# A change to a kernel

A Trainium2 kernel in raw Bass for eight cores. Each change is traced through the code before it is run; then its result is given, and at the end why.

## The inputs

From the reference program:

~~~python
D_MODEL = 2048
BATCH = 1
SEQ = 512
DEPTH = 1
DEC_BATCH = 8
DEC_SEQ = 16
PAST_LEN = 1024
CHUNK = 64
HEAD_DIM = 128
H_FOX = 8
H_BAND = 8
W_FOX = H_FOX * HEAD_DIM
W_BAND = H_BAND * HEAD_DIM
LEFT_CHUNKS = 8
BAND_CHUNKS = LEFT_CHUNKS + 1
BAND_WINDOW = LEFT_CHUNKS * CHUNK
REL_MAX = 128
Q_BLOCK = 128
N_KEYS = 128
N_EXPERTS = N_KEYS * N_KEYS
PEER_HEADS = 8
PEER_TOPK = 16
PEER_QDIM = 256
PEER_HALF = PEER_QDIM // 2
PEER_BLOCK = 128
EPS = 1e-6
FORGET_BIAS = 3.0
ADA_SCALE = 0.5
C_IN = 3 * W_FOX + H_FOX + 3 * W_BAND + 2 * D_MODEL
kernel_name = 'fox_band_peer_adaln_streaming_step'
_drawn_inputs = setup_inputs
def setup_inputs(seed: int = 0) -> dict:
    key = jax.random.key(seed)
    ks = jax.random.split(key, 24)
    nrm = lambda k, shape, s: jax.random.normal(k, shape, jnp.float32) * s
    band_len = min(BAND_WINDOW, PAST_LEN)
    return {
        'x_prompt': nrm(ks[0], (BATCH, SEQ, D_MODEL), 1.0),
        'x_sample': nrm(ks[1], (DEC_BATCH, DEC_SEQ, D_MODEL), 1.0),
        'c_prompt': nrm(ks[2], (BATCH, D_MODEL), 1.0),
        'c_sample': nrm(ks[3], (DEC_BATCH, D_MODEL), 1.0),
        'cache_fox_k': nrm(ks[4], (DEPTH, DEC_BATCH, PAST_LEN, H_FOX, HEAD_DIM), 1.0),
        'cache_fox_v': nrm(ks[5], (DEPTH, DEC_BATCH, PAST_LEN, H_FOX, HEAD_DIM), 1.0),
        'cache_fox_logf': jax.nn.log_sigmoid(FORGET_BIAS + nrm(ks[6], (DEPTH, DEC_BATCH, PAST_LEN, H_FOX), 1.0)),
        'cache_band_k': nrm(ks[7], (DEPTH, DEC_BATCH, band_len, H_BAND, HEAD_DIM), 1.0),
        'cache_band_v': nrm(ks[8], (DEPTH, DEC_BATCH, band_len, H_BAND, HEAD_DIM), 1.0),
        'w_ada': nrm(ks[9], (DEPTH, D_MODEL, 6 * D_MODEL), ADA_SCALE * D_MODEL ** -0.5),
        'b_ada': nrm(ks[10], (DEPTH, 6 * D_MODEL), 0.01),
        'norm_mix': 1.0 + nrm(ks[11], (DEPTH, D_MODEL), 0.01),
        'norm_ffn': 1.0 + nrm(ks[12], (DEPTH, D_MODEL), 0.01),
        'w_in': nrm(ks[13], (DEPTH, D_MODEL, C_IN), D_MODEL ** -0.5),
        'b_forget': FORGET_BIAS + nrm(ks[14], (DEPTH, H_FOX), 0.5),
        'rel_bias': nrm(ks[15], (DEPTH, H_BAND, 2 * REL_MAX + 1), 0.5),
        'w_branch_fox': nrm(ks[16], (DEPTH, W_FOX, D_MODEL), W_FOX ** -0.5),
        'w_branch_band': nrm(ks[17], (DEPTH, W_BAND, D_MODEL), W_BAND ** -0.5),
        'w_out': nrm(ks[18], (DEPTH, D_MODEL, D_MODEL), D_MODEL ** -0.5),
        'w_query': nrm(ks[19], (DEPTH, D_MODEL, PEER_HEADS * PEER_QDIM), D_MODEL ** -0.5),
        'sub_keys': nrm(ks[20], (DEPTH, PEER_HEADS, 2, N_KEYS, PEER_HALF), PEER_HALF ** -0.5),
        'expert_u': nrm(ks[21], (DEPTH, N_EXPERTS, D_MODEL), D_MODEL ** -0.5),
        'expert_v': nrm(ks[22], (DEPTH, N_EXPERTS, D_MODEL), 1.0),
        'norm_final': 1.0 + nrm(ks[23], (D_MODEL,), 0.01),
    }
def setup_inputs(seed=0):
    import zlib
    import numpy as np
    out = dict(_drawn_inputs(seed))
    spreads = {}
    factors = {'cache_fox_logf': 13.344,
     'cache_band_k': 2.686,
     'norm_mix': 5.972,
     'norm_ffn': 11.108,
     'rel_bias': 2.801,
     'norm_final': 33.128}
    for name, (base, spread) in spreads.items():
        noise = np.random.default_rng([zlib.crc32(name.encode()), seed]).standard_normal(out[name].shape)
        drawn = base * np.exp(spread * noise) if base else spread * noise
        out[name] = __import__('jax').numpy.asarray(drawn.astype(out[name].dtype))
    for name, factor in factors.items():
        out[name] = (out[name] * factor).astype(out[name].dtype)
    return out
~~~

## The kernel

This version passes the check below. Parts that the changes do not touch are left out, as marked.

~~~python
from contextlib import ExitStack
import numpy as np
import concourse.bass as bass
from concourse import mybir
F32 = mybir.dt.float32
F32R = mybir.dt.float32r
U32 = mybir.dt.uint32
ALU = mybir.AluOpType
ACT = mybir.ActivationFunctionType
AX = mybir.AxisListType
P = 128
CORES = 8
D = 2048
DC = D // P
TP = 512
NB, TS = 8, 16
CH = TP // CORES
OWN = TS + CH
T = TS + TP
# ... lines 20 to 26 left out
WIDE = 512
NBLK = D // WIDE
# ... lines 29 to 35 left out
ADA_FIRST = 2 * NBLK
ADA_LATE = ADA_BLOCKS - 2
ADA_ORDER = [half * NBLK + j for j in range(NBLK) for half in (1, 0)] + list(range(ADA_FIRST, ADA_BLOCKS))
CHUNKS = DC // NBLK
PARTS = 4
# ... lines 41 to 46 stand in the diff
class Chip:
    def __init__(self, nc, ctx):
        self.nc, self.ctx = nc, ctx
# ... lines 50 to 55 left out
        self.full_at = []
    def sb(self, name, shape, dt=F32, ctx=None):
        return (ctx or self.ctx).enter_context(self.nc.sbuf_tensor(name, shape, dt))
    def sem(self, name):
        return self.nc.alloc_semaphore(name=name)
# ... lines 61 to 73 left out
    def full_slot(self, dve):
        u = self.emptied
        self.emptied += 1
        dve.wait_ge(*self.full_at[u])
        return self.slot(u)
class WeightStream:
    def __init__(self, c, plan):
        self.c, self.plan = c, plan
        self.raw = c.sb("weight_raw", [P, RAW, TILE])
        self.hi = [c.sb(f"weight_hi{s}", [P, TILE], F32R) for s in range(SPLIT)]
        self.lo = [c.sb(f"weight_lo{s}", [P, TILE], F32R) for s in range(SPLIT)]
        self.loaded = [c.sem(f"weight_loaded{s}") for s in range(RAW)]
        self.rounded = c.sem("weight_rounded")
        self.divided = {who: c.sem(f"weight_divided_{who}") for who in ("pool", "dve")}
        self.split_used, self.whole_used = c.sem("weight_split_used"), c.sem("weight_whole_used")
        self.count = []
        self.cut = []
        seen = {"whole": 0, "split": 0, "pool": 0, "dve": 0}
        for kind, _ in plan:
            both = "whole" if kind == "whole" else "split"
            self.count.append(seen[both])
            self.cut.append(seen[kind])
# ... lines 96 to 103 stand in the diff
            if n >= RAW:
                before = n - RAW
                kind = self.plan[before][0]
                if kind == "whole":
                    sp.wait_ge(self.whole_used, self.count[before] + 1)
                else:
                    sp.wait_ge(self.divided[kind], self.cut[before] + 1)
# ... lines 111 to 145 stand in the diff
    k = {n: c.sb(f"const_{n}", list(inp[n].shape)) for n in names}
    at = 0
# ... lines 148 to 151 left out
class Ada:
    def __init__(self, c, ws, k):
        self.c, self.ws, self.k = c, ws, k
# ... lines 155 to 161 left out
    def multiply_tile(self, pe, n, i):
# ... lines 163 to 171 left out
        mm.then_inc(self.ws.whole_used, 1)
# ... lines 173 to 175 left out
    def copy(self, dve, n):
        dve.wait_ge(self.ws.whole_used, self.last_tile[n] + 1)
        if n >= 2:
            dve.wait_ge(*self.c.full_at[self.turned_slot[n - 2]])
        dve.tensor_copy(self.rows[n % 2][:], self.c.bank(4 + n % 2)).then_inc(self.rows_ready, 1)
    def turn(self, pe, n):
        c = self.c
        a, _ = c.take_slot(pe)
# ... lines 184 to 197 left out
        a, _ = c.full_slot(dve)
# ... lines 199 to 211 left out
    def store(self, act, n, read):
        m = n - ADA_FIRST
        act.wait_ge(self.c.out_read, read)
        act.dma_start(self.dram[m], self.staged[:]).then_inc(self.stored, 16)
# ... lines 216 to 222 stand in the diff
        chunk, at = i * KPT + kk, slice(kk * WIDE, (kk + 1) * WIDE)
        pe.matmul(out, x_hi(chunk), w_hi[:, at], start=(chunk == 0), stop=False, skip_group_check=True)
        pe.matmul(out, x_hi(chunk), w_lo[:, at], start=False, stop=False, skip_group_check=True)
        mm = pe.matmul(out, x_lo(chunk), w_hi[:, at], start=False, stop=(chunk == tiles * KPT - 1), skip_group_check=True)
    mm.then_inc(ws.split_used, 1)
def whole_product(ws, pe, out, x, tiles):
    for i in range(tiles):
        w = ws.next_whole(pe)
        for kk in range(KPT):
            chunk = i * KPT + kk
# ... lines 233 to 239 stand in the diff
        w_hi, w_lo = ws.next_split(pe)
        for kk in range(kt):
            chunk, at = i * kt + kk, slice(kk * P, (kk + 1) * P)
            for j, (w, x) in enumerate(((w_hi, x_hi), (w_hi, x_lo), (w_lo, x_hi))):
                for h in range(2):
# ... lines 245 to 251 stand in the diff
    for e in range(2):
        out = c.take_slot(pe)
        for i in range(CHUNKS):
            chunk, at = j * CHUNKS + i, slice((e * CHUNKS + i) * P, (e * CHUNKS + i + 1) * P)
            for way, (w, x) in enumerate(((w_hi, x_hi), (w_hi, x_lo), (w_lo, x_hi))):
                for h in range(2):
                    mm = pe.matmul(out[h][:, 0:HALF], w[:, at], x[:, chunk, h * HALF:(h + 1) * HALF],
                                   start=(i == 0 and way == 0), stop=(i == CHUNKS - 1 and way == 2))
        if e == 0:
            mm.then_inc(c.out_ready, 1)
# ... lines 262 to 268 stand in the diff
    parts = [(j, u) for j in range(NBLK - 1) for u in range(PARTS)]
    for tile in range(ADA_FIRST * WIDE_TILES):
        n, i = divmod(tile, WIDE_TILES)
        steps.append(("ada", n, i))
        if i == 0 and n:
            steps.append(("ada_turn", n - 1))
# ... lines 275 to 280 left out
    ada = [(n, i) for n in range(ADA_FIRST, ADA_LATE) for i in range(WIDE_TILES)]
    gate = [(g, i) for g in range(2 * NBLK) for i in range(WIDE_TILES)]
    turns, stores = [], []
    def some_ada(count):
# ... lines 285 to 290 left out
        for n, i in ada[:count]:
            steps.append(("ada", n, i))
            if i == WIDE_TILES - 1:
                turns.append(n)
        del ada[:count]
    def some_gate(count):
        for g, i in gate[:count]:
            steps.append(("gate", g, i))
            if i == WIDE_TILES - 1:
                stores.append(("gate_store", g))
# ... lines 301 to 307 stand in the diff
    for p in range(2, 2 * PAIRS):
        for m in range(4):
            steps.append(("kv", p, m))
# ... lines 311 to 317 left out
            if m == 3:
                stores.append(("kv_store", p))
            steps.append((("scores", "turn_v", "turn", "values")[m], p - 1))
# ... lines 321 to 327 stand in the diff
    for step in (("scores", last), ("turn_v", last), ("turn", last), ("s_scores", 1), ("values", last), ("s_vrows", 1),
                 ("s_turn", 1), ("s_values", 1), ("s_back", 1)):
        steps.append(step)
        some_ada(0)
        some_gate(3)
    some_ada(0)
    return steps
# ... lines 335 to 340 stand in the diff
    past = (PAST, BW)
    with ExitStack() as tmp:
        sb = lambda name, shape, dt=F32: c.sb(name, shape, dt, tmp)
        with ExitStack() as before:
            x = c.sb("x_features", [P, DC, T], F32, before)
        xm_hi, xm_lo = (sb(f"xm_{n}", [P, DC, T], F32R) for n in ("hi", "lo"))
        mult = sb("x_mult", [P, DC, 2])
# ... lines 348 to 350 left out
        value = shared[:, 0:4 * T].rearrange("p (b t) -> p b t", t=T)
# ... lines 352 to 366 left out
        rstd = sb("x_rstd", [P, T])
        lg = rstd[0:H, :]
        z, mn, ex = lg, s_prob[0:H, 0:T], s_prob[0:H, T:2 * T]
# ... lines 370 to 372 left out
        (scored, maxed, exped, recip, probed, f_step, f_act, zeroed, past_in, s_bias_in, logf_stored, pad_ready) = (
            c.sem(n) for n in ("scored", "maxed", "exped", "recip", "probed", "forget_step", "forget_act", "q_pad_zeroed",
# ... lines 375 to 382 stand in the diff
        gate_read, gate_full = c.sem("gate_read"), {}
        gate_stored = c.sem("gate_stored")
        bias_in = [c.sem(f"band_bias_in{b}") for b in range(2)]
        kv_stored = [c.sem(f"kv_stored{b}") for b in range(2)]
# ... lines 387 to 412 stand in the diff
                            pool.tensor_tensor(xm_lo[:, i, :], value[:, i % 4, :], xm_hi[:, i, :].bitcast(F32),
                                               ALU.subtract).then_inc(lo_pool, 1)
                    elif step == ("part", NBLK - 1, PARTS - 1):
# ... lines 416 to 421 stand in the diff
                own = lambda buf: lambda i: buf[:, i, 0:OWN]
# ... lines 423 to 429 stand in the diff
                    mm.then_inc(summed, 1)
                c.full_at.append((summed, DC))
                pe.wait_ge(ada.cond_ready, 1)
                for step in steps:
                    name = step[0]
                    if name == "part":
                        j, u = step[1], step[2]
                        if u == 0:
                            pe.wait_ge(lo_pool, (j + 1) * CHUNKS // 2)
                            pe.wait_ge(lo_dve, (j + 1) * CHUNKS // 2)
# ... lines 440 to 472 left out
                    elif name == "gate":
                        g, i = step[1], step[2]
                        if i == 0 and g:
# ... lines 476 to 482 stand in the diff
                            kv_slot[step[1]] = c.filled
                    elif name == "ada":
                        if step[2] == 0 and steps.index(step) > steps.index(("s_scores", 0)):
                            pe.wait_ge(exped, place[("s_scores", 0)] + 1)
                        ada.multiply_tile(pe, step[1], step[2])
# ... lines 488 to 515 left out
                    elif name == "turn":
                        p = step[1]
                        a, _ = c.take_slot(pe)
                        pe.wait_ge(probed, place[("scores", p)] + 1)
# ... lines 520 to 534 left out
                    elif name == "s_scores":
# ... lines 536 to 538 left out
                        pe.wait_ge(ada.rows_ready, sum(s[0] == "ada" for s in steps[:steps.index(step)]) // WIDE_TILES)
# ... lines 540 to 549 left out
                        for j in range(nbk):
                            for odd in range(2):
                                for gh in range(2):
# ... lines 553 to 558 left out
                                    mm.then_inc(ws.whole_used, 1)
# ... lines 560 to 578 left out
                    elif name == "s_turn":
# ... lines 580 to 582 left out
                        pe.wait_ge(probed, place[("s_scores", r)] + 1)
# ... lines 584 to 591 left out
                    elif name == "s_values":
# ... lines 593 to 596 left out
                        for n, t in enumerate([nk, *range(nk)]):
                            tile = v_rows if t == nk else ws.next_whole(pe)
                            for g in range(PAIRS):
                                pair, both = slice(g * PW, (g + 1) * PW), slice(2 * g * HD, 2 * (g + 1) * HD)
                                lhs = s_prob_t[0:TS, nk, pair] if t == nk else s_prob_t[:, t, pair]
                                mm = pe.matmul(a[pair, 0:2 * HD], lhs, tile[:, both], start=(n == 0), stop=(n == nk),
# ... lines 603 to 609 stand in the diff
                        pe.wait_ge(c.out_read, probs["o", step[1]])
                        for odd in range(2):
# ... lines 612 to 614 left out
            @block.scalar
            def _(act):
# ... lines 617 to 639 stand in the diff
                            act.wait_ge(normed_ready, i + 1)
                            if i >= 4:
                                act.wait_ge(*lo_done[i - 4])
                            act.activation(value[:, i % 4, TS:T], x[:, i, TS:T], ACT.Identity, scale=mult[:, i, 0:1],
# ... lines 644 to 649 stand in the diff
                            act.dma_start(bias[:, b, :], inp["band_bias"][b]).then_inc(bias_in[b], 16)
                    elif name == "forget":
# ... lines 652 to 662 left out
                    elif name == "scores":
# ... lines 664 to 666 left out
                        if step[1] == PAIRS - 1:
                            act.wait_ge(exped, i + 1)
                            act.dma_start(k["mask"][:], inp["band_mask"]).then_inc(mask_in, 16)
                        elif PAIRS <= step[1] < 2 * PAIRS - 2:
                            b = step[1] % 2
                            act.dma_start(bias[:, b, :], inp["band_bias"][step[1] - PAIRS + 2]).then_inc(bias_in[b], 16)
                        elif step[1] == 2 * PAIRS - 1:
                            act.dma_start(s_bias[:, 0:L[1]], inp["sample_bias"]).then_inc(s_bias_in, 16)
# ... lines 675 to 687 left out
                act.wait_ge(ada.stored, 16 * (ADA_LATE - ADA_FIRST))
                act.wait_ge(logf_stored, 16)
            @block.vector
            def _(dve):
                def read(op):
                    op.then_inc(c.out_read, 1)
                def softmax(i, scores, p_out):
# ... lines 695 to 697 left out
                    dve.tensor_reduce(stat[:, 0:1], scores, AX.X, ALU.max, negate=True).then_inc(maxed, 1)
                    dve.wait_ge(exped, i + 1)
# ... lines 700 to 705 stand in the diff
                    op = dve.tensor_scalar(rstd[:, h * HALF:(h + 1) * HALF], sums[h][:, 0:HALF], 1.0 / D, EPS,
                                           ALU.mult, ALU.add)
                op.then_inc(var, 1)
                dve.wait_ge(var, 1)
                dve.sem_inc(c.out_read, 1)
# ... lines 711 to 722 stand in the diff
                        group = slice(j * CHUNKS, (j + 1) * CHUNKS)
                        dve.wait_ge(c.out_read, c.emptied)
                        dve.scalar_tensor_tensor(out=mult[:, group, :], in0=ada.features[:, DC + j * CHUNKS:DC + (j + 1) * CHUNKS, :],
                                                 scalar=1.0, in1=k["norm_mix"][:, group].unsqueeze(2).broadcast_to([P, CHUNKS, 2]),
                                                 op0=ALU.add, op1=ALU.mult).then_inc(mult_ready, 1)
                        for i in range(j * CHUNKS, (j + 1) * CHUNKS):
                            dve.wait_ge(affine, i + 1)
                            dve.tensor_copy(xm_hi[:, i, :], value[:, i % 4, :]).then_inc(hi, 1)
                            if i % 2:
                                dve.wait_ge(hi, i + 1)
                                dve.tensor_tensor(xm_lo[:, i, :], value[:, i % 4, :], xm_hi[:, i, :].bitcast(F32),
                                                  ALU.subtract).then_inc(lo_dve, 1)
                    elif name == "part":
                        j, u = step[1], step[2]
                        if j:
                            dve.wait_ge(c.out_read, emptied["part", j - 1, u])
# ... lines 739 to 753 left out
                    elif name == "forget":
# ... lines 755 to 757 left out
                        dve.tensor_scalar(z[:, HALF:T], b[0:H, 0:HALF], k["b_forget"][:], None, ALU.add).then_inc(f_step, 1)
                        dve.wait_ge(f_step, 1)
                        dve.sem_inc(c.out_read, 1)
                        dve.tensor_scalar(mn, z[:], 0.0, None, ALU.min).then_inc(f_step, 1)
# ... lines 762 to 774 stand in the diff
                    elif name == "forget_turn":
                        a, _ = c.full_slot(dve)
# ... lines 777 to 787 left out
                    elif name == "gate" and step[2] == WIDE_TILES - 1:
                        g = step[1]
                        dve.wait_ge(ws.split_used, gate_full[g])
# ... lines 791 to 793 left out
                    elif name == "kv":
# ... lines 795 to 801 left out
                        read(dve.tensor_copy(kv[:, p % 2, m, HALF:T], b[:, 0:HALF]))
                    elif name == "ada" and step[2] == WIDE_TILES - 1:
# ... lines 804 to 809 stand in the diff
                        slot = c.full_slot(dve)
                        for a in range(2):
                            op = dve.tensor_copy(v_tok[:, a].rearrange("p t d -> p (t d)"), slot[a])
                        read(op)
                    elif name == "turn":
                        a, _ = c.full_slot(dve)
                        read(dve.tensor_copy(prob_t[:].rearrange("p t q -> p (t q)"), a))
                    elif name == "values":
# ... lines 818 to 828 stand in the diff
                        dve.tensor_copy(v_rows[:, 0:512], a[0:TS, :])
                        read(dve.tensor_copy(v_rows[:, 512:1024], b[0:TS, :]))
                    elif name == "s_turn":
# ... lines 832 to 849 left out
def third_stage(c, inp, ws, ada, k, y_t, gate_rows, x_own, idx_t, gate_t, x_norm, ada_rows):
    nc = c.nc
    with ExitStack() as tmp:
# ... lines 853 to 856 left out
        part = square[:, 0:2 * WIDE].rearrange("t (b n) -> t b n", n=WIDE)
# ... lines 858 to 877 left out
        sem = {n: c.sem(f"third_{n}") for n in ("gated", "scaled", "x2", "squares", "root", "xn", "modulated", "shifted", "step", "exp", "found")}
        end = len(ws.plan)
        first_query = c.emptied + 2 * NBLK + 2 + NBLK + 2
        def query_slot(eng, n, which):
            u = first_query + 3 * n + which
            eng.wait_ge(*c.full_at[u])
            return c.slot(u)[0]
        ada.late = ada_rows
        with nc.Block() as block:
            @block.sync
            def _(sp):
# ... lines 889 to 891 left out
                sp.dma_start(x_own[:], inp["x_own"]).then_inc(small_in, 16)
                early = ADA_LATE - ADA_FIRST
                sp.dma_start(ada_rows[:, 0:early * WIDE].rearrange("t (n c) -> t n c", c=WIDE),
                             ada.dram[0:early].rearrange("n t c -> t n c")).then_inc(ada_in, 16)
                sp.dma_start(gain[:], inp["norm_ffn"].broadcast_to([OWN, D])).then_inc(small_in, 16)
                sp.dma_start(keys[:], inp["sub_keys"]).then_inc(small_in, 16)
# ... lines 898 to 953 left out
            def _(act):
# ... lines 955 to 962 left out
                act.activation(col[:, 1:2], col[:, 1:2], ACT.Sqrt).then_inc(sem["root"], 1)
# ... lines 964 to 979 left out
            def _(dve):
# ... lines 981 to 989 left out
                for g in range(2 * NBLK):
# ... lines 991 to 995 left out
                    else:
                        dve.tensor_tensor(part[:, g % 2], a[0:OWN, :], sig[:, r, at], ALU.mult).then_inc(sem["scaled"], 1)
# ... lines 998 to 1002 left out
                for n in range(NBLK):
# ... lines 1004 to 1007 left out
                    dve.tensor_tensor(x_own[:, at], x_own[:, at], part[:, n % 2], ALU.add).then_inc(sem["x2"], 1)
                scale_at = slice(2 * D, 3 * D)
                dve.scalar_tensor_tensor(out=gain[:], in0=ada_rows[:, scale_at], scalar=1.0, in1=gain[:],
                                         op0=ALU.add, op1=ALU.mult).then_inc(sem["scaled"], 1)
# ... lines 1012 to 1014 left out
                dve.tensor_scalar(col[:, 1:2], col[:, 0:1], 1.0 / D, EPS, ALU.mult, ALU.add).then_inc(sem["xn"], 1)
                dve.wait_ge(sem["root"], 1)
                dve.reciprocal(col[:, 2:3], col[:, 1:2]).then_inc(sem["xn"], 1)
                dve.wait_ge(sem["xn"], 2)
                for first in range(0, NBLK, 2):
                    blocks = [slice(n * WIDE, (n + 1) * WIDE) for n in (first, first + 1)]
                    for at in blocks:
                        dve.scalar_tensor_tensor(out=x_norm[:, at], in0=x_own[:, at], scalar=col[:, 2:3], in1=gain[:, at],
                                                 op0=ALU.mult, op1=ALU.mult).then_inc(sem["xn"], 1)
# ... lines 1024 to 1030 left out
                    op.then_inc(sem["step"], 1)
                    done[0] += 1
                    dve.wait_ge(sem["step"], done[0])
                def retrieve(n):
# ... lines 1035 to 1072 left out
                    dve.tensor_tensor(best[:, hs], best[:, hs], most[:, hs, :].broadcast_to([OWN, 2, TOPK]),
                                      ALU.subtract).then_inc(sem["shifted"], 1)
# ... lines 1075 to 1085 left out
                dve.scalar_tensor_tensor(out=found[:, 0, :], in0=found[:, 0, :], scalar=float(NKEY), in1=found[:, 1, :],
                                         op0=ALU.mult, op1=ALU.add).then_inc(sem["found"], 1)
# ... lines 1088 to 1092 left out
                dve.tensor_tensor(chosen[:, 2], best[:], total[:, 1].unsqueeze(2).broadcast_to([OWN, H, TOPK]),
                                  ALU.mult).then_inc(sem["found"], 1)
# ... lines 1095 to 1100 left out
def expert_stage(c, inp, ws, ada_rows, k, x_own, idx_t, gate_t, x_norm, y_out):
    nc = c.nc
    with ExitStack() as tmp:
        sb = lambda name, shape, dt=F32: c.sb(name, shape, dt, tmp)
        rows = sb("expert_rows", [P, RING, D])
        x_hi, x_lo = (sb(f"token_{n}", [P, D], F32R) for n in ("hi", "lo"))
# ... lines 1107 to 1115 left out
        (cleared, x_split, picked, spread, dotted, zeroed, gelu, gated, widened, summed, copied, joined, added, done, square_done, root, stored) = (
            c.sem(f"expert_{n}") for n in ("cleared", "x_split", "picked", "spread", "dotted", "zeroed", "gelu", "gated", "widened", "summed",
                                            "copied", "joined", "added", "done", "square", "root", "stored"))
        with nc.Block() as block:
            @block.sync
            def _(sp):
                sp.dma_start(gain, inp["norm_final"].broadcast_to([OWN, D])).then_inc(gain_in, 16)
                for i, half in enumerate((slice(0, D // 2), slice(D // 2, D))):
                    sp.wait_ge(done, 4 + i)
                    sp.dma_start(y_out[:, half], x_norm[:, half]).then_inc(stored, 16)
                sp.wait_ge(stored, 32)
            @block.gpsimd
            def _(pool):
                for buf in (x_hi, x_lo):
                    pool.memset(buf[:].bitcast(F32), 0.0).then_inc(cleared, 1)
                for i in range(2 * OWN):
                    if i >= RING:
# ... lines 1133 to 1135 left out
                        else:
                            pool.wait_ge(summed, before - OWN + 1)
# ... lines 1138 to 1143 left out
            def _(pe):
# ... lines 1145 to 1157 left out
                for t in range(OWN):
# ... lines 1159 to 1165 left out
                    mm.then_inc(summed, 1)
# ... lines 1167 to 1171 left out
            def _(act):
# ... lines 1173 to 1180 left out
                for n in range(NBLK):
                    act.wait_ge(added, n + 1)
                    at = slice(n * WIDE, (n + 1) * WIDE)
                    act.activation(square[:, at], x_own[:, at], ACT.Square, accum_out=col[:, 3 + n:4 + n]).then_inc(square_done, 1)
                act.wait_ge(done, 2)
                act.activation(col[:, 1:2], col[:, 1:2], ACT.Sqrt).then_inc(root, 1)
            @block.vector
            def _(dve):
                dve.wait_ge(x_split, 1)
                dve.tensor_tensor(x_lo[0:OWN, :], x_norm[:], x_hi[0:OWN, :].bitcast(F32), ALU.subtract).then_inc(x_split, 1)
# ... lines 1191 to 1198 left out
                dve.tensor_tensor(weight[:], weight[:], gate_t[:], ALU.mult).then_inc(gated, 1)
# ... lines 1200 to 1206 left out
                dve.wait_ge(summed, OWN)
# ... lines 1208 to 1210 left out
                for n, at in enumerate(blocks):
                    dve.wait_ge(joined, n + 1)
                    dve.tensor_tensor(square[:, at], c.bank(4 + n)[0:OWN, :], ada_rows[:, 3 * D + n * WIDE:3 * D + (n + 1) * WIDE],
                                      ALU.mult).then_inc(copied, 1)
# ... lines 1215 to 1219 left out
                dve.tensor_scalar(col[:, 1:2], col[:, 0:1], 1.0 / D, EPS, ALU.mult, ALU.add).then_inc(done, 1)
                dve.wait_ge(root, 1)
# ... lines 1222 to 1224 left out
                for half in (slice(0, D // 2), slice(D // 2, D)):
                    dve.scalar_tensor_tensor(out=x_norm[:, half], in0=x_own[:, half], scalar=col[:, 2:3], in1=gain[:, half],
                                             op0=ALU.mult, op1=ALU.mult).then_inc(done, 1)
# ... lines 1228 to 1230 left out
def build(nc, inp, proj, logf, y_out):
    with ExitStack() as ctx:
        c = Chip(nc, ctx)
        plan, counts, last_tile, whole = [], {}, {}, 0
        source = {"forget": ("w_forget", "pool"), "query": ("w_query_in", "dve"), "kv": ("w_kv", "pool"),
                  "part": ("w_kv_first", "pool"), "ada": ("w_ada", "whole"), "gate": ("w_gate", "dve")}
        for step in mix_schedule():
# ... lines 1238 to 1242 left out
                plan += [("whole", tiles[i]) for i in range(n)]
                whole += n
                continue
            array, kind = source[step[0]]
            if step[0] == "ada":
                plan.append((kind, inp[array][ADA_ORDER[step[1]] * WIDE_TILES + step[2]]))
                whole += 1
                last_tile[step[1]] = whole - 1
                continue
# ... lines 1252 to 1257 stand in the diff
            whole += inp[array].shape[0]
        for n in range(ADA_LATE, ADA_BLOCKS):
            plan += [("whole", inp["w_ada"][n * WIDE_TILES + i]) for i in range(WIDE_TILES)]
            whole += WIDE_TILES
            last_tile[n] = whole - 1
        k = load_consts(c, inp, CONSTS)
        ws = WeightStream(c, plan)
        ws.mix_from = mix_from
        ada = Ada(c, ws, k)
        ada.last_tile, ada.turned_slot = last_tile, {}
# ... lines 1268 to 1282 left out
def shared_layout(a):
# ... lines 1284 to 1288 left out
    part = {"fq": w_in[:, 0:w], "fk": w_in[:, w:2 * w], "fv": w_in[:, 2 * w:f0], "bq": w_in[:, f1:f1 + w],
# ... lines 1290 to 1334 left out
def core_layout(a, core):
# ... lines 1336 to 1345 left out
    for n, length in (("fox", PAST), ("band", BW)):
        key, val = a[f"cache_{n}_k"][0][core], a[f"cache_{n}_v"][0][core]
        caches[f"{n}_k"] = np.ascontiguousarray(key.reshape(length // 512, 512, 2, 2, 2, HD).transpose(
            0, 4, 2, 5, 3, 1)).reshape(-1, P, TILE)
# ... lines 1350 to 1356 stand in the diff
        "mask": np.concatenate([fox_mask, fox_mask]), "band_mask": np.ascontiguousarray(band_mask),
        "cum_mask": np.ascontiguousarray(cum.reshape(TP // P, P, TP).transpose(1, 0, 2)),
        "band_bias": np.ascontiguousarray(a["rel_bias"][0][:, np.clip(d, -REL, REL) + REL].reshape(PAIRS, P, TP)),
    }
def kernel(**inputs):
# ... lines 1362 to 1367 left out
    inp = {n[3:]: nc.dram_tensor(n, v.shape, mybir.dt.from_np(v.dtype), kind="ExternalInput").ap()
# ... lines 1369 to 1383 left out
~~~

## The check

Each version is built for the chip and then run in the instruction-level simulator with its race detector on. The run must end, and the outputs must be finite and agree with the reference within bounds. A version can fail by a data race, a semaphore race, a deadlock, NaN or inf, wrong values, a read of memory that it has not written, or a refusal by the build. The simulator fills memory that was never written with NaN and refuses most reads of bytes that still belong to an earlier tile. The race detector takes semaphore waits and drains, with what follows from them, as order. Queue order serves between TensorE's matmuls and transposes, except in the row-tile case below; on another engine it does not order a compute instruction's write after an earlier compute instruction's read, whatever the distance. It also counts as data races, when nothing orders them, two engines on one PSUM bank and 32-partition quadrant, reads included; two matmuls from different row tiles of one tiling mode into one bank and quadrant; and two Pool instructions in which different Q7 cores both read or both write the same 16 partitions, the cores being counted from each operand's start partition. A wait on an engine's compute instruction covers its earlier compute instructions. Most reads of SBUF or PSUM bytes last written under another tensor's name are refused, padding included.

## Change 1, to the kernel above

~~~diff
--- before.py
+++ after.py
@@ -41,6 +41,7 @@
 TILE = 1024
 KPT = TILE // WIDE
 RAW, SPLIT = 8, 3
+AHEAD = 3
 RING = 6
 GROUPS = 4
 PER_GROUP = OWN // GROUPS
@@ -96,8 +97,15 @@
             seen[both] += 1
             if kind != "whole":
                 seen[kind] += 1
-        self.issued = self.cut_hi = self.at = 0
+        self.split_at = [n for n, (kind, _) in enumerate(plan) if kind != "whole"]
+        self.whole_at = [n for n, (kind, _) in enumerate(plan) if kind == "whole"]
+        self.issued = self.cut_hi = self.used_split = self.used_whole = 0
         self.cut_lo = {"pool": 0, "dve": 0}
+    def ready_splits(self, wholes, splits, extra, reach):
+        until = splits
+        while until < min(splits + extra, len(self.split_at)) and self.split_at[until] < wholes + splits + reach:
+            until += 1
+        return until
     def load(self, sp, until):
         while self.issued < min(until, len(self.plan)):
             n = self.issued
@@ -111,35 +119,33 @@
             sp.dma_start(self.raw[:, n % RAW], self.plan[n][1]).then_inc(self.loaded[n % RAW], 16)
             self.issued += 1
     def round(self, act, until):
-        while self.cut_hi < min(until, len(self.plan)):
-            n = self.cut_hi
+        while self.cut_hi < until:
+            j = self.cut_hi
+            n = self.split_at[j]
             self.cut_hi += 1
-            if self.plan[n][0] == "whole":
-                continue
-            j = self.count[n]
             act.wait_ge(self.loaded[n % RAW], 16 * (n // RAW + 1))
             if j >= SPLIT:
                 act.wait_ge(self.split_used, j - SPLIT + 1)
             act.activation(self.hi[j % SPLIT][:], self.raw[:, n % RAW], ACT.Copy).then_inc(self.rounded, 1)
     def subtract(self, eng, who, until):
-        while self.cut_lo[who] < min(until, len(self.plan)):
-            n = self.cut_lo[who]
+        while self.cut_lo[who] < until:
+            j = self.cut_lo[who]
+            n = self.split_at[j]
             self.cut_lo[who] += 1
             if self.plan[n][0] != who:
                 continue
-            j = self.count[n]
             eng.wait_ge(self.rounded, j + 1)
             eng.tensor_tensor(self.lo[j % SPLIT][:], self.raw[:, n % RAW], self.hi[j % SPLIT][:].bitcast(F32),
                               ALU.subtract).then_inc(self.divided[who], 1)
     def next_split(self, pe):
-        n = self.at
-        j = self.count[n]
-        self.at += 1
+        j = self.used_split
+        n = self.split_at[j]
+        self.used_split += 1
         pe.wait_ge(self.divided[self.plan[n][0]], self.cut[n] + 1)
         return self.hi[j % SPLIT], self.lo[j % SPLIT]
     def next_whole(self, pe):
-        n = self.at
-        self.at += 1
+        n = self.whole_at[self.used_whole]
+        self.used_whole += 1
         pe.wait_ge(self.loaded[n % RAW], 16 * (n // RAW + 1))
         return self.raw[:, n % RAW]
 def load_consts(c, inp, names):
@@ -216,7 +222,7 @@
 def wide_product(ws, pe, out, x_hi, x_lo, tiles):
     for i in range(tiles):
         wide_tile(ws, pe, out, x_hi, x_lo, i, tiles)
-    ws.c.full_at.append((ws.split_used, ws.count[ws.at - 1] + 1))
+    ws.c.full_at.append((ws.split_used, ws.used_split))
 def wide_tile(ws, pe, out, x_hi, x_lo, i, tiles):
     w_hi, w_lo = ws.next_split(pe)
     for kk in range(KPT):
@@ -233,7 +239,7 @@
             mm = pe.matmul(out, x(chunk), w[:, kk * WIDE:(kk + 1) * WIDE], start=(chunk == 0),
                            stop=(chunk == tiles * KPT - 1), skip_group_check=True)
         mm.then_inc(ws.whole_used, 1)
-    ws.c.full_at.append((ws.whole_used, ws.count[ws.at - 1] + 1))
+    ws.c.full_at.append((ws.whole_used, ws.used_whole))
 def narrow_product(ws, pe, out, x_hi, x_lo):
     kt = TILE // P
     for i in range(DC // kt):
@@ -245,7 +251,7 @@
                     mm = pe.matmul(out[h][:, 0:HALF], w[:, at], x[:, chunk, h * HALF:(h + 1) * HALF],
                                    start=(chunk == 0 and j == 0), stop=(chunk == DC - 1 and j == 2))
         mm.then_inc(ws.split_used, 1)
-    ws.c.full_at.append((ws.split_used, ws.count[ws.at - 1] + 1))
+    ws.c.full_at.append((ws.split_used, ws.used_split))
 def part_product(ws, pe, j, x_hi, x_lo):
     c = ws.c
     w_hi, w_lo = ws.next_split(pe)
@@ -262,7 +268,7 @@
             c.count_fill()
         else:
             mm.then_inc(ws.split_used, 1)
-            c.full_at.append((ws.split_used, ws.count[ws.at - 1] + 1))
+            c.full_at.append((ws.split_used, ws.used_split))
 WIDE_TILES = DC // KPT
 def mix_schedule():
     steps = []
@@ -301,7 +307,7 @@
         del gate[:count]
     stores += [("kv_store", 0), ("kv_store", 1)]
     for step in (("forget",), ("query", 0), ("forget_turn",), ("query", 1), ("forget_sum",), ("scores", 0), ("query", 2),
-                 ("turn_v", 0), ("turn", 0), ("query", 3), ("values", 0)):
+                 ("turn_v", 0), ("turn", 0), ("query", 3), ("values", 0), ("pad", 0)):
         steps.append(step)
         if step[0] == "query":
             some_ada(6)
@@ -321,7 +327,7 @@
             if p == PAIRS + 1:
                 steps.append((("s_scores", "s_vrows", "s_turn", "s_values")[m], 0))
             if p == PAIRS + 2 and m == 0:
-                steps.append(("s_back", 0))
+                steps += [("s_back", 0), ("pad", 1)]
     some_ada(len(ada))
     some_ada(0)
     last = 2 * PAIRS - 1
@@ -335,6 +341,32 @@
 def tiles_of_step(step):
     return {"forget": 2, "query": WIDE_TILES, "kv": 2, "ada": 1, "gate": 1, "part": 1}.get(
         step[0], (8, 4)[step[1]] if step[0] in ("s_scores", "s_values") else 0)
+def earlier_splits(plan):
+    moved, passed = [], []
+    for tile in plan:
+        at = len(moved)
+        if tile[0] != "whole":
+            while at and len(moved) - at < AHEAD and moved[at - 1][0] == "whole" and passed[at - 1] < SPLIT - 1:
+                at -= 1
+                passed[at] += 1
+        moved.insert(at, tile)
+        passed.insert(at, 0)
+    return moved
+def split_limits(ws, steps):
+    wholes = splits = 0
+    mixing = False
+    limits = {}
+    for step in steps:
+        n = tiles_of_step(step)
+        if step[0] in ("ada", "s_scores", "s_values"):
+            wholes += n
+        else:
+            splits += n
+        mixing = mixing or step == ("part", NBLK - 1, 0)
+        limits[step] = (ws.ready_splits(wholes, splits, SPLIT, RAW) if mixing else
+                        ws.ready_splits(wholes, splits, SPLIT - 1, RAW // 2),
+                        ws.ready_splits(wholes, splits, SPLIT - 1, RAW))
+    return limits
 def mix_stage(c, inp, ws, ada, k, y_t, gate_rows, proj, logf_out):
     nc = c.nc
     steps = mix_schedule()
@@ -375,8 +407,9 @@
                                "forget_past_in", "sample_bias_in", "logf_stored", "q_pad_ready"))
         first_in, cond_in, later_in = c.sem("first_in"), c.sem("cond_in"), c.sem("later_in")
         x_in = [c.sem(f"x_in{q}") for q in range(4)]
-        (squared, summed, var, root, inverse, mult_ready, normed_ready, affine, hi, lo_pool, lo_dve) = (
-            c.sem(f"norm1_{n}") for n in ("squared", "summed", "var", "root", "inverse", "mult", "normed", "affine", "hi", "lo_pool", "lo_dve"))
+        squared = {who: c.sem(f"norm1_squared_{who}") for who in ("act", "dve")}
+        (summed, var, root, inverse, mult_ready, normed_ready, affine, hi, lo_pool, lo_dve) = (
+            c.sem(f"norm1_{n}") for n in ("summed", "var", "root", "inverse", "mult", "normed", "affine", "hi", "lo_pool", "lo_dve"))
         lo_done = [(lo_pool, i // 2 + 1) if i % 2 == 0 else (lo_dve, i // 2 + 1) for i in range(DC)]
         new_ready = c.sem("kv_new_ready")
         cum_in, mask_in = c.sem("cum_mask_in"), c.sem("band_mask_in")
@@ -387,26 +420,23 @@
         L = [n + TS for n in past]
         emptied, u = {}, c.emptied + 1
         for step in steps:
-            u += {"ada": 0, "gate": 0, "norm": 0, "part": 2, "query": 2, "s_turn": 2, "scores": 0, "s_scores": 0, "kv_store": 0, "ada_store": 0, "gate_store": 0}.get(step[0], 1)
+            u += {"ada": 0, "gate": 0, "norm": 0, "pad": 0, "part": 2, "query": 2, "s_turn": 2, "scores": 0, "s_scores": 0, "kv_store": 0, "ada_store": 0, "gate_store": 0}.get(step[0], 1)
             emptied[step] = u
         kv_read = {p: emptied[("part", NBLK - 1, 2 * p + 1) if p < 2 else ("kv", p, 3)] for p in range(2 * PAIRS)}
         attended = [s for s in steps if s[0] in ("scores", "s_scores")]
         place = {s: i for i, s in enumerate(attended)}
         head = lambda p, a: (p // PAIRS, 2 * (p % PAIRS) + a)
+        limits = split_limits(ws, steps)
         with nc.Block() as block:
             @block.sync
             def _(sp):
                 sp.dma_start(k["cond"][:], inp["cond"]).then_inc(cond_in, 16)
                 for q in range(4):
-                    sp.dma_start(x[:, 4 * q:4 * q + 4, :],
-                                 inp["x_features"][4 * q:4 * q + 4].rearrange("k p t -> p k t")).then_inc(x_in[q], 16)
+                    sp.dma_start(x[:, 4 * q:4 * q + 4, :], inp["x_features"][:, 4 * q:4 * q + 4, :]).then_inc(x_in[q], 16)
                 ws.load(sp, ws.mix_from + RAW)
             @block.gpsimd
             def _(pool):
-                at = 0
                 for step in steps:
-                    at += tiles_of_step(step)
-                    ws.subtract(pool, "pool", min(at + 2, ws.mix_from))
                     if step[0] == "norm":
                         for i in range(step[1] * CHUNKS, (step[1] + 1) * CHUNKS, 2):
                             pool.wait_ge(hi, i + 1)
@@ -416,6 +446,7 @@
                         pool.wait_ge(lo_dve, DC // 2)
                         pool.wait_ge(lo_pool, DC // 2)
                         pool.memset(q_pad, 0.0).then_inc(zeroed, 1)
+                    ws.subtract(pool, "pool", limits[step][0])
             @block.tensor
             def _(pe):
                 kv_slot, probs, part_slot = {}, {}, {}
@@ -423,7 +454,7 @@
                 pe.wait_ge(first_in, 16)
                 sums = c.take_slot(pe)
                 for i in range(DC):
-                    pe.wait_ge(squared, i + 1)
+                    pe.wait_ge(squared["dve" if i % 2 else "act"], i // 2 + 1)
                     for h in range(2):
                         mm = pe.matmul(sums[h][:, 0:HALF], k["ones"][:], value[:, i % 4, h * HALF:(h + 1) * HALF],
                                        start=(i == 0), stop=(i == DC - 1))
@@ -476,7 +507,7 @@
                             pe.wait_ge(gate_read, g)
                         wide_tile(ws, pe, c.bank(7)[0:OWN, :], own(xm_hi), own(xm_lo), i, WIDE_TILES)
                         if i == WIDE_TILES - 1:
-                            gate_full[g] = ws.count[ws.at - 1] + 1
+                            gate_full[g] = ws.used_split
                     elif name == "kv":
                         narrow_product(ws, pe, c.take_slot(pe), xm_hi, xm_lo)
                         if step[2] == 3:
@@ -603,7 +634,7 @@
                                                skip_group_check=True)
                             if t < nk:
                                 mm.then_inc(ws.whole_used, 1)
-                        c.full_at.append((ws.whole_used, ws.count[ws.at - 1] + 1))
+                        c.full_at.append((ws.whole_used, ws.used_whole))
                         probs["o", r] = c.filled
                     elif name == "s_back":
                         a, _ = c.take_slot(pe)
@@ -617,23 +648,22 @@
                 act.dma_start(k["first"][:], inp["first"]).then_inc(first_in, 16)
                 act.wait_ge(cond_in, 16)
                 act.activation(ada.cond_act[:], k["cond"][:], ACT.Silu).then_inc(ada.cond_ready, 1)
-                for i in range(DC):
+                for i in range(0, DC, 2):
                     if i % 4 == 0:
                         act.wait_ge(x_in[i // 4], 16)
                     if i >= 4:
                         act.wait_ge(summed, i - 3)
-                    act.activation(value[:, i % 4, :], x[:, i, :], ACT.Square).then_inc(squared, 1)
+                    act.activation(value[:, i % 4, :], x[:, i, :], ACT.Square).then_inc(squared["act"], 1)
                 act.wait_ge(var, 1)
                 act.activation(rstd[:], rstd[:], ACT.Sqrt).then_inc(root, 1)
                 for name in LATER:
                     act.dma_start(k[name][:], inp[name]).then_inc(later_in, 16)
                 act.dma_start(past_rows[:, 0:PAST], inp["cache_logf"]).then_inc(past_in, 16)
                 act.dma_start(cum[:], inp["cum_mask"]).then_inc(cum_in, 16)
-                at = 0
                 for step in steps:
-                    at += tiles_of_step(step)
-                    ws.round(act, min(at + SPLIT, ws.mix_from))
                     name = step[0]
+                    if name != "norm":
+                        ws.round(act, limits[step][0])
                     if name == "norm":
                         act.wait_ge(mult_ready, step[1] + 1)
                         for i in range(step[1] * CHUNKS, (step[1] + 1) * CHUNKS):
@@ -644,6 +674,7 @@
                                            bias=ada.features[:, i, 0:1])
                             act.activation(value[:, i % 4, 0:TS], x[:, i, 0:TS], ACT.Identity, scale=mult[:, i, 1:2],
                                            bias=ada.features[:, i, 1:2]).then_inc(affine, 1)
+                        ws.round(act, limits[step][0])
                     elif name == "forget_sum":
                         act.wait_ge(c.out_read, emptied[step])
                         for b in range(2):
@@ -700,6 +731,12 @@
                     dve.reciprocal(stat[:, 2:3], stat[:, 1:2]).then_inc(recip, 1)
                     dve.wait_ge(recip, i + 1)
                     dve.tensor_scalar(p_out, p_out, stat[:, 2:3], None, ALU.mult).then_inc(probed, 1)
+                for i in range(1, DC, 2):
+                    if i % 4 == 1:
+                        dve.wait_ge(x_in[i // 4], 16)
+                    if i >= 4:
+                        dve.wait_ge(summed, i - 3)
+                    dve.tensor_tensor(value[:, i % 4, :], x[:, i, :], x[:, i, :], ALU.mult).then_inc(squared["dve"], 1)
                 dve.wait_ge(first_in, 16)
                 sums = c.full_slot(dve)
                 for h in range(2):
@@ -711,12 +748,8 @@
                 dve.wait_ge(root, 1)
                 dve.reciprocal(rstd[:], rstd[:]).then_inc(inverse, 1)
                 dve.wait_ge(inverse, 1)
-                for i in range(DC):
-                    dve.tensor_tensor(x[:, i, :], x[:, i, :], rstd[:], ALU.mult).then_inc(normed_ready, 1)
-                at = 0
                 for step in steps:
-                    at += tiles_of_step(step)
-                    ws.subtract(dve, "dve", min(at + 2, ws.mix_from))
+                    ws.subtract(dve, "dve", limits[step][1])
                     name = step[0]
                     if name == "norm":
                         j = step[1]
@@ -762,13 +795,11 @@
                         dve.tensor_scalar(ex, z[:], 0.0, None, ALU.max).then_inc(f_step, 1)
                         dve.wait_ge(f_step, 3)
                         dve.tensor_tensor(ex, mn, ex, ALU.subtract).then_inc(f_step, 1)
-                        ws.subtract(dve, "dve", at + 3)
                         dve.wait_ge(f_act, 2)
                         dve.wait_ge(past_in, 16)
                         dve.tensor_tensor(lg, mn, lg, ALU.subtract).then_inc(f_step, 1)
                         dve.wait_ge(f_step, 5)
                         dve.tensor_copy(past_rows[:, PAST:PAST + TS], lg[:, 0:TS]).then_inc(f_step, 1)
-                        ws.subtract(dve, "dve", at + 5)
                         dve.wait_ge(f_step, 6)
                         dve.tensor_tensor_scan(past_rows[:], k["ones"][0:H, 0:1].broadcast_to([H, PAST + TS]), past_rows[:], 0.0,
                                                ALU.mult, ALU.subtract).then_inc(f_step, 1)
@@ -804,6 +835,9 @@
                         ada.copy(dve, step[1])
                     elif name == "ada_turn":
                         ada.keep(dve, step[1])
+                        if step[1] < ADA_FIRST and step[1] % 2 == 0:
+                            for i in range(step[1] // 2 * CHUNKS, (step[1] // 2 + 1) * CHUNKS):
+                                dve.tensor_tensor(x[:, i, :], x[:, i, :], rstd[:], ALU.mult).then_inc(normed_ready, 1)
                     elif name == "scores":
                         softmax(place[step], c.bank(6), prob[:])
                     elif name == "turn_v":
@@ -818,11 +852,13 @@
                         r, h0 = head(step[1], 0)
                         a, _ = c.full_slot(dve)
                         read(dve.tensor_copy(y_t[:, r, h0:h0 + 2, TS:OWN], a[:, 0:2 * CH].rearrange("p (a t) -> p a t", t=CH)))
-                    elif name == "s_scores":
+                    elif name == "pad":
                         r = step[1]
                         dve.wait_ge(zeroed, 1)
                         dve.wait_ge(c.out_read, c.emptied)
                         dve.tensor_copy(q_pad[:, :, 0:TS], q_t[:, r * H:(r + 1) * H, 0:TS]).then_inc(pad_ready, 1)
+                    elif name == "s_scores":
+                        r = step[1]
                         softmax(place[step], c.bank(4, 3)[:, 0:L[r]], s_prob[:, 0:L[r]])
                     elif name == "s_vrows":
                         a, b = c.full_slot(dve)
@@ -1252,6 +1288,7 @@
             at = counts.get(step[0], 0)
             plan += [(kind, inp[array][at + i]) for i in range(n)]
             counts[step[0]] = at + n
+        plan = earlier_splits(plan)
         mix_from = len(plan)
         for array in ("w_branch", "w_out", "w_peer_query"):
             plan += [("whole", inp[array][i]) for i in range(inp[array].shape[0])]
@@ -1350,7 +1387,7 @@
         caches[f"{n}_v"] = np.ascontiguousarray(val.reshape(length // P, P, H * HD))
     return {
         **caches,
-        "x_features": np.ascontiguousarray(x.T.reshape(DC, P, T)),
+        "x_features": np.ascontiguousarray(x.T.reshape(DC, P, T).transpose(1, 0, 2)),
         "x_own": np.ascontiguousarray(x[:OWN]),
         "cond": np.pad(cond.T.reshape(DC, P, 2).transpose(1, 0, 2), ((0, 0), (0, 0), (0, QUAD - 2))),
         "cache_logf": np.ascontiguousarray(a["cache_fox_logf"][0][core].T),
~~~

### Trace

1. Hunks in order.
- Constant `AHEAD`; no buffer.
- `WeightStream`: `split_at`, `whole_at`, `ready_splits`; `round`/`subtract` count splits; `next_split`/`next_whole` get separate counters. Touches `raw`, `hi`, `lo`, `loaded`, `rounded`, `divided`.
- `full_at` and `gate_full` take `used_split`/`used_whole`.
- Schedule: new steps `("pad", 0)`, `("pad", 1)`.
- `earlier_splits` reorders the plan; `split_limits` sets limits per step.
- `squared` becomes two semaphores; odd squares go to VectorE.
- `x_features` becomes [P, DC, T] on host and in the DMA.
- Pool subtracts after its step body; ScalarE rounds after the body on "norm", before it elsewhere.
- The multiply of `x` by `rstd` moves into `ada_turn`.
- Two extra `subtract` calls in "forget" go; the `q_pad` copy moves from "s_scores" to "pad".

2. Input DMA. Host: `x.T.reshape(DC, P, T).transpose(1, 0, 2)` gives element [p, k, t] = x.T[k*128+p, t]. The slice `[:, 4q:4q+4, :]` has the shape of `x[:, 4q:4q+4, :]`, with the same contents as the old rearrange. Closed.

3. Squares. ScalarE does i = 0, 2, 4..14 and waits `x_in[i // 4]` at i = 0, 4, 8, 12; i = 2 uses the same quarter. VectorE does i = 1, 3..15 and waits at i = 1, 5, 9, 13. TensorE waits `squared["dve" if i % 2 else "act"]` at `i // 2 + 1`: act 1, dve 1, act 2, ..., dve 8. Each semaphore has one writer. Can square 5 overwrite slot 1 too early? It waits `summed >= 2`, which says matmul 1 is done; square 15 waits 12, matmul 11. Matmul 1 needs only squares 0 and 1, so there is no cycle. `x*x` has both SBUF inputs on the same partitions.

4. Moved normalisation. `if step[1] < ADA_FIRST and step[1] % 2 == 0` fires at turns 0, 2, 4, 6, giving chunks 0-3, 4-7, 8-11, 12-15: 16 increments of `normed_ready` in order. Turn 2j is emitted when block 2j+1 starts; norm j needs both its scale and its shift block (`ADA_ORDER` puts them at 2j and 2j+1), so the multiply precedes norm j on VectorE. ScalarE waits `normed_ready, i + 1`.
Is the in-place write of `x` ordered after the earlier square reads? `full_slot` waits `summed` at 16, which needs all squares of both engines. Closed.

5. `rstd` now lives until turn 6, and `lg = rstd[0:H, :]` is overwritten at "forget". Does queue order alone stand between those VectorE accesses? Norm 3 waits `affine` at 16, ScalarE's 16th affine waits `normed_ready` 16, so the multiplies are complete. Closed.
`x` belongs to the `before` stack, released before `xm_hi` is allocated, so `xm_hi` may overlay `x`. They have the same shape and element size; if they share a start, chunk i lies on chunk i. Turn 2 reads `x` chunks 4-7 after `xm_hi` chunks 0-3 may be written: other bytes. `xm_hi[i]` is written after `affine, i + 1`, which covers both multiply and ScalarE read. ScalarE already read later `x` chunks after earlier `xm_hi` writes, so exact alignment was already relied upon.

6. Plan order. `earlier_splits` moves a split only past "whole" tiles, at most 3 places, and a whole is passed at most twice. Relative order inside wholes, inside splits, and inside each of pool/dve stays. Hence `count`, `cut` and `last_tile` stay right, and `used_split` after a product equals the old `count[...] + 1`. All tiles after `mix_from` are whole, so later stages consume the same order.

7. Buffer reuse. `load` waits for tile n-8: `whole_used` or `divided[kind]`. A divided tile has been read by the round and the subtract. `round` waits `split_used >= j - 2` before writing `hi[j % 3]`; that release means TensorE finished tile j-3, whose `divided` came first. `lo[j % 3]` is written after `rounded >= j + 1`, so it inherits the order. First trip: j = 0, 1, 2 without wait; j = 3 waits 1. Closed.

8. Deadlock through loads. At a step with totals W and S, an extra split at position n < W+S+8 needs tile n-8 < W+S released. Any prefix of the moved plan has no more wholes than the old prefix, so a whole there belongs to this or an earlier step. A split there has a smaller index than the one being rounded; Pool's limit equals ScalarE's, and VectorE's covers S+1 under mixing. In the other direction, TensorE's whole of this step sits at most 2 places late, so its load needs tiles at least 6 back from W+S; splits moved at most 3 places, so those belong to earlier steps whose limits all engines already include.

9. Deadlock through `split_used`. Under mixing ScalarE may round j = S+2 before its own body, waiting `split_used >= S`: the whole of this step's split work. Printed split steps wait only on earlier things: gate waits `gate_read, g`, a part waits `lo_pool`/`lo_dve` of the preceding norm, slots wait earlier reads. Before mixing, j = S+1 waits only S-1.
At part (3,0), S = 13, limit 16: j = 15 waits 13, and part (3,0) needs norm 3, finished in front on ScalarE. For "norm" the round stands after the body, so VectorE and Pool are not held.
VectorE's reach of 8 exceeds ScalarE's 4 before mixing, which could ask for an unrounded tile. The splits there are parts, of kind "pool", and `subtract` continues over them. At forget, S = 18: VectorE takes 18 and 19, ScalarE's limit is up to 21. Closed.

10. Pool order. Its "norm" body waits `hi`, then subtracts. TensorE's tile of part (j,u) is covered at the latest at that step on Pool, whose body waits nothing except at part (3,3) for `lo` counts already due from norm 3. Closed.

11. "s_scores" and pad. Its whole tiles must be consumed before loads that VectorE's `subtract` may wait for; a copy of `q_pad` behind that `subtract` could have closed a cycle. Now pad 0 stands after `("values", 0)` and pad 1 after `("s_back", 0)`, both before their "s_scores". `zeroed` is waited on. Does pad 1 overwrite `q_pad` under s_scores 0? VectorE's softmax of s_scores 0 has depended on its scores in an earlier step, so the matmuls are done. `emptied` gets `"pad": 0`, and `wait_ge(c.out_read, c.emptied)` covers the earlier query copies.

12. Does pad 1 find heads 8-15 of `q_t` written? One query is 4 tiles; a narrow product takes two, so each query gives two heads, and queries 0-3 give heads 0-7 for pad 0. Queries 4-7 are issued in lines 311-317, left out. Pad 1 comes at p = 6, m = 0; the printed lines do not contradict queries at p = 2..5. The `q_pad` zeros had to survive from part (3,3) anyway, so its bytes were reserved earlier.

13. No SBUF growth; one more semaphore. Limits are keyed by unique steps.

14. Weighing: no fault is established. The riskiest new accesses are the late `x` multiply, closed by `act.wait_ge(normed_ready, i + 1)` with the `affine` wait, and the early pad 1, which depends on unseen query placement. The run-ahead limits show no cycle. The forecast is a pass.

Verdict before the run: it passes the check (chance of passing: 80 in 100).

### Result

The version passed the check. It also gave the right result on a Trainium2 chip.

## Why change 1 passed

A near version deadlocked:

~~~text
DeadlockException: Deadlock detected!
simulate(): machine quiescent with 36 timeline(s) still parked — deadlock:
  core 0 I-1741: parked on SemWait { wait: SyncWait { sync_type: semaphore, id: 109, ant_name: Some("weight_loaded7"), wait_mode: sem_ge_imm, wait_value: Some(176), wait_reg: None }, receive_overhead_ns: 29 }
  core 0 I-214: parked on SemWait { wait: SyncWait { sync_type: semaphore, id: 111, ant_name: Some("weight_divided_pool"), wait_mode: sem_ge_imm, wait_value: Some(14), wait_reg: None }, receive_overhead_ns: 0 }
[cut]
~~~

From that version to this one:

~~~diff
--- before.py
+++ after.py
@@ -343,11 +343,13 @@
         step[0], (8, 4)[step[1]] if step[0] in ("s_scores", "s_values") else 0)
 def earlier_splits(plan):
-    moved = []
+    moved, passed = [], []
     for tile in plan:
         at = len(moved)
         if tile[0] != "whole":
-            while at and len(moved) - at < AHEAD and moved[at - 1][0] == "whole":
+            while at and len(moved) - at < AHEAD and moved[at - 1][0] == "whole" and passed[at - 1] < SPLIT - 1:
                 at -= 1
+                passed[at] += 1
         moved.insert(at, tile)
+        passed.insert(at, 0)
     return moved
 def split_limits(ws, steps):
~~~

The weak place is `earlier_splits`: a split moved ahead of whole tiles delays them in load order, while TensorE still wants them in schedule order. `passed[at - 1] < SPLIT - 1` lets only two splits overtake one whole. That whole then stands at most two places late, and with `RAW` at 8 its load needs a tile at least six back, which earlier steps, or the same step before it, consume or divide.

The near version had only the `AHEAD` test, which bounds each split but not each whole. The last three of the 64 first-phase ada tiles stay adjacent, and every following split may step over all three: six last parts, two forget tiles and eight query tiles, until the next ada tile. The 62nd whole then has 61 wholes and 26 splits in front, so it is tile 87. `weight_loaded7` at 176 is exactly tile 87 (slot 7, eleventh use).

`weight_divided_pool` at 14 asks for part (3,1). It is likely the loader, stopped before tile 87. Whatever holds that part back, tile 87 cannot load: it takes the slot of tile 79, which is split 18, and `round` writes split 18 only after 16 splits are used, while TensorE in front of the 62nd whole has used at most 12. The message cuts the other parked timelines, and the placement of the earlier parts is left out. The rule comes from the code.

The trace in hindsight. The forecast was right. Step 8 decided it, with step 6's "a whole is passed at most twice": `SPLIT - 1` is 2, and the near run shows the circle that bound prevents.

Step 12 is false: "One query is 4 tiles" and "each query gives two heads". `tiles_of_step` gives `WIDE_TILES`, which is 16 // 2 = 8; eight tiles of 128 by 1024 are 2048 by 512, four heads. The printed queries 0 to 3 therefore cover all 16 heads, so "Queries 4-7" are not needed and pad 1 has its sources before p = 2. The doubt in step 14 about unseen query placement falls with it.

The pass settles the `x` and `xm_hi` overlay of step 5, which rested on an unseen alignment, for this build.

To carry over. When a change reorders a shared load ring against the order of use, bound how far each overtaken tile can be delayed, not only how far each moved tile travels. Compare that delay with the ring's depth and with what may be consumed before the delayed tile.
